# A change to a kernel

A Trainium2 kernel in raw Bass. Each change is traced through the code before it is run; then its result is given, and at the end why.

## The inputs

From the reference program:

~~~python
D_MODEL = 1024
BATCH = 1
SEQ = 512
DEPTH = 2
N_MIXERS = 2
EPS = 1e-6
SSM_EXPAND = 2
SSM_D_INNER = SSM_EXPAND * D_MODEL
SSM_HEAD_DIM = 64
SSM_HEADS = SSM_D_INNER // SSM_HEAD_DIM
SSM_GROUPS = 8
SSM_HEADS_PER_GROUP = SSM_HEADS // SSM_GROUPS
SSM_STATE = 128
SSM_CONV = 4
SSM_CHUNK = 128
SSM_BC_DIM = SSM_GROUPS * SSM_STATE
SSM_CONV_DIM = SSM_D_INNER + 2 * SSM_BC_DIM
SSM_IN_DIM = SSM_D_INNER + SSM_CONV_DIM + SSM_HEADS
ATT_HEAD_DIM = 64
ATT_Q_HEADS = D_MODEL // ATT_HEAD_DIM
ATT_KV_HEADS = 4
ATT_GQA = ATT_Q_HEADS // ATT_KV_HEADS
ATT_WIDTH = ATT_Q_HEADS * ATT_HEAD_DIM
ATT_KV_WIDTH = ATT_KV_HEADS * ATT_HEAD_DIM
ATT_IN_DIM = 2 * ATT_WIDTH + 2 * ATT_KV_WIDTH
WINDOW = 128
ATT_BLOCK = 128
ROPE_THETA = 500000.0
ROPE_DIM = ATT_HEAD_DIM // 4
N_SSM_LAYERS = (DEPTH + 1) // 2
N_ATT_LAYERS = DEPTH // 2
DEPTH_2 = 1
GDN_HEADS = 4
GDN_HEAD_DIM = 128
MLSTM_HEADS = 4
MLSTM_HEAD_DIM = 128
GDN_W = GDN_HEADS * GDN_HEAD_DIM
CONV_WIDTH = 4
GDN_CHUNK = 64
def setup_inputs(seed=0):
    out = dict(first_inputs(seed))
    for name, value in second_inputs(seed + 1).items():
        if name != "x":
            out[name + "_2"] = value
    return out
def setup_inputs(seed=0):
    import zlib
    import numpy as np
    out = dict(_drawn_inputs(seed))
    spreads = {}
    factors = {'att_sinks': 7.412,
     'norm_mix_w_2': 8.0,
     'gdn_norm_w_2': 22.122,
     'mlstm_i_bias_2': 41.374,
     'mlstm_norm_w_2': 64.0,
     'norm_xa_w_2': 22.646,
     'norm_mem_w_2': 22.414,
     'norm_ffn_w_2': 64.0,
     'peer_u_2': 2.676,
     'norm_final_w_2': 32.342}
    for name, (base, spread) in spreads.items():
        noise = np.random.default_rng([zlib.crc32(name.encode()), seed]).standard_normal(out[name].shape)
        drawn = base * np.exp(spread * noise) if base else spread * noise
        out[name] = __import__('jax').numpy.asarray(drawn.astype(out[name].dtype))
    for name, factor in factors.items():
        out[name] = (out[name] * factor).astype(out[name].dtype)
    return out
~~~

## The kernel

This version passes the check below. Parts that the changes do not touch are left out, as marked.

~~~python
from contextlib import ExitStack
import concourse.bass as bass
from concourse import mybir
F32 = mybir.dt.float32
F32R = mybir.dt.float32r
U32 = mybir.dt.uint32
I32 = mybir.dt.int32
ALU = mybir.AluOpType
ACT = mybir.ActivationFunctionType
AX = mybir.AxisListType
P = 128
SEQ = 512
TT = SEQ // P
# ... lines 14 to 20 left out
HEADS, HD = 32, 64
GROUPS, STATE = 8, 128
HPG = HEADS // GROUPS
CONV = 4
XS_T, BC_T = DI // P, GROUPS * STATE // P
CM_T = XS_T + 2 * BC_T
QH, KVH, AD = 16, 4, 64
QW, KVW = QH * AD, KVH * AD
HEAD_ORDER = [8 * a + 4 * b + i for a in range(2) for i in range(4) for b in range(2)]
# ... lines 30 to 32 left out
GH, GD = 4, 128
MH, MD = 4, 128
MEM = 256
XH, XD = 4, 256
# ... lines 37 to 53 left out
        _, per, base = self.turn
        assert self.n == per
        self.turn, self.n = None, base + count * per
class Machine:
# ... lines 58 to 63 left out
        self.banks = [ctx.enter_context(nc.psum_tensor(f"bank{i}", [P, 512], F32)) for i in range(8)]
# ... lines 65 to 73 left out
        self.dve_step = ctx.enter_context(nc.semaphore("dve_step"))
        self.act_step = ctx.enter_context(nc.semaphore("act_step"))
        self.pool_step = ctx.enter_context(nc.semaphore("pool_step"))
        sb = lambda n, s, d=F32: ctx.enter_context(nc.sbuf_tensor(n, s, d))
        self.ident = sb("ident", [P, P])
        self.ones = sb("ones", [P, P])
        self.zero = sb("zero", [P, 1])
        self.upto = sb("upto", [P, P])
        self.after = sb("after", [P, P])
# ... lines 83 to 85 left out
        self.floor = nc.sbuf_base
# ... lines 87 to 95 left out
    def open_parts(self, scope):
        self.parts = scope.enter_context(self.nc.sbuf_tensor(f"w_parts_{self.unit}", [P, 2, 2, UNIT], F32R))
    def at(self, kb, name, shape, dtype=F32):
        return self.nc.alloc_sbuf_tensor_at(name, shape, dtype, offset=self.floor + int(kb * 1024))
    def place_parts(self):
        self.parts = self.at(PARTS_AT, f"w_parts_{self.unit}", [P, 2, 2, UNIT], F32R)
    def steps(self, eng, sem):
        return Steps(eng, sem, self.steps_at.get(id(sem), 0))
    def keep(self, steps):
        self.steps_at[id(steps.sem)] = steps.n
# ... lines 106 to 111 left out
        at = self.ins["col_at"][name] + i
# ... lines 113 to 130 left out
def split_weights(m, pool, n):
# ... lines 132 to 134 left out
    def four(i, first, fresh):
        for s in range(RING):
# ... lines 137 to 141 left out
            high, low = (m.parts[:, s % 2, x, :] for x in range(2))
# ... lines 143 to 151 left out
def split_ahead(m, pool, n, parts=None, pause=None):
    for u in range(m.split, m.split + n):
        high, low = ((m.parts if parts is None else parts)[:, u % 2, x, :] for x in range(2))
# ... lines 155 to 210 left out
class NormTurn:
    def __init__(self, m, c, name, src, turned, gain, tiles, width, banks, kb, kb_diag):
        self.m, self.src, self.turned = m, src, turned
        self.gain, self.tiles, self.width, self.banks = gain, tiles, width, banks
# ... lines 215 to 218 left out
        self.sums_ready, self.mean_ready, self.rstd_ready, self.diag_ready = sem("sums"), sem("mean"), sem("rstd"), sem("diag")
# ... lines 220 to 249 left out
    def scalar_turned(self, act):
        for k in range(self.width // P):
            act.wait_ge(self.turned_in_bank, k + 1)
            act.activation(self.turned[0][:, k, :], self.banks[k % len(self.banks)][:, 0:self.tiles * P], ACT.Copy,
                           scale=self.gain(k)).then_inc(self.high_ready, 1)
# ... lines 255 to 262 left out
        self.sums = m.at(kb, name + "_sums", [P, pieces, TT])
# ... lines 264 to 307 left out
        mm = pe.transpose(self.bank(k)[:, t * P:(t + 1) * P], self.src[:, t, k * P:(k + 1) * P], self.m.ident[:, :])
# ... lines 309 to 328 left out
class PlainOut(Out):
# ... lines 330 to 334 left out
    def tensor(self, pe, before_bank=nothing, beside=nothing):
        def after(ch, kk):
# ... lines 337 to 350 left out
        for ch in range(2):
# ... lines 352 to 373 left out
class NormedOut(Out):
# ... lines 375 to 378 left out
        self.sums = m.at(kb + 4, name + "_sums", [P, 2, TT])
# ... lines 380 to 393 left out
    def vector(self, dve, step):
        st, y = self.stat, self.y
        dve.wait_ge(self.gain_loaded, 16)
        for ch in range(2):
            for t in range(TT):
                here = slice(ch * 512, (ch + 1) * 512)
                dve.wait_ge(self.squared, TT * ch + t + 1)
                last = dve.tensor_tensor(y[:, t, here], self.bank_of(ch, t)[:, :], self.gain_row[:, here], ALU.mult)
# ... lines 402 to 415 left out
    def scalar(self, act):
        for ch in range(2):
            for t in range(TT):
                self.wait(act, ch, t)
                act.activation(self.junk[:, t, ch * 512:(ch + 1) * 512], self.bank_of(ch, t)[:, :], ACT.Square,
                               accum_out=self.sums[:, ch, t:t + 1]).then_inc(self.squared, 1)
# ... lines 422 to 431 left out
def set_up(m):
    nc = m.nc
    with ExitStack() as c:
        const = m.sem(c, "const")
        block = c.enter_context(nc.Block())
        @block.sync
        def _(sp):
            load_tokens(m, sp, 0)
            sp.dma_start(m.cols[:, :], m.ins["cols"]).then_inc(m.cols_loaded, 16)
        @block.gpsimd
        def _(pool):
            pool.memset(m.zero[:, :], 0.0)
            pool.memset(m.ident[:, :], 0.0).then_inc(const, 1)
            pool.memset(m.ones[:, :], 1.0).then_inc(const, 1)
            pool.wait_ge(const, 2)
            pool.affine_select(out=m.ident[:, :], in_=m.ident[:, :], compare_op=ALU.not_equal, fill=1.0, base=0,
                               pattern=[[-1, P]], channel_multiplier=1)
            pool.affine_select(out=m.upto[:, :], in_=m.ones[:, :], compare_op=ALU.is_ge, fill=0.0, base=0,
                               pattern=[[1, P]], channel_multiplier=-1)
            pool.affine_select(out=m.after[:, :], in_=m.ones[:, :], compare_op=ALU.is_gt, fill=0.0, base=0,
                               pattern=[[-1, P]], channel_multiplier=1)
def mamba(m, mem_h):
    nc = m.nc
    with ExitStack() as c:
        sb = lambda n, s, d=F32: c.enter_context(nc.sbuf_tensor(n, s, d))
        dt_raw = sb("ssm_dt_raw", [P, TT, HEADS])
# ... lines 458 to 467 stand in the diff
def convolve(m, dve, step, tiles, u1, taps, bias, row, acc, silu_done, conv_done):
    tap_at = m.ins["col_at"][taps]
    dve.sem_inc(conv_done, 4)
    with dve.Fori(0, tiles // 4) as i:
        step.loop(i, 16)
        for b in range(4):
            tap = lambda n: m.cols[:, bass.ds(i * 16 + (tap_at + 4 * b + n), 1)]
# ... lines 475 to 489 left out
def silu_convolved(act, tiles, conved, acc, silu_done, conv_done):
    act.sem_inc(silu_done, 2)
    with act.Fori(0, tiles // 2) as i:
        for b in range(2):
            act.wait_ge(conv_done, i * 2 + (4 + b + 1))
            act.activation(conved[:, i * 2 + b, :], acc[:, b, :], ACT.Silu).then_inc(silu_done, 1)
def split_small(pool, w, parts, loaded, split):
# ... lines 497 to 499 left out
    pool.tensor_tensor(parts[:, 1, :, :], w[:, :, :], parts[:, 0, :, :], ALU.subtract).then_inc(split, 1)
class SmallOut:
    def __init__(self, m, c, name, width, banks, kb):
        self.m, self.width, self.banks = m, width, banks
# ... lines 504 to 508 left out
    def tensor(self, pe, h):
        wide, turned = self.banks
# ... lines 511 to 521 left out
    def scalar(self, act, dst, rms):
        act.wait_ge(self.done, 1)
        act.activation(self.narrow[0:self.width, :], self.banks[0][0:self.width, :], ACT.Copy).then_inc(self.copied, 1)
# ... lines 525 to 527 left out
def mamba_in(m, z_gate, conved, dt_raw, rows):
    nc, ins = m.nc, m.ins
    ZC = DI // 512
    with ExitStack() as c:
# ... lines 532 to 544 left out
        block = c.enter_context(nc.Block())
        @block.sync
        def _(sp):
            load_tokens(m, sp, 1)
            sp.dma_start(m.ring[:, 0, :], ins["weights"][0]).then_inc(m.w_loaded[0], 16)
            for n in (2, 3):
                load_tokens(m, sp, n)
            stream_weights(m, sp, RING)
            sp.dma_start(raw.w[:, :, :], ins["ssm_w_dt"]).then_inc(raw.loaded, 16)
            for n, name in enumerate(("ssm_dt_bias", "ssm_a_log", "ssm_d")):
                sp.dma_start(rows[:, n, :], m.row(name, HEADS)).then_inc(rows_loaded, 16)
            stream_weights(m, sp, 4 * ZC + CM_T)
            sp.wait_ge(rows_loaded, 48)
        @block.gpsimd
        def _(pool):
            split_weights(m, pool, 4 * ZC + CM_T)
            split_small(pool, raw.w, raw.parts, raw.loaded, raw.split)
# ... lines 562 to 581 left out
        def _(dve):
            step = m.steps(dve, m.dve_step)
            for k in range(DT):
                turn.vector(dve, k)
            rms.vector(dve, step)
            row.vector_diag(dve)
            row.vector(dve, step)
            convolve(m, dve, step, CM_T, u1, "ssm_conv_w", "ssm_conv_b", row.row[:, :], acc, silu_done, conv_done)
            m.keep(step)
        @block.scalar
        def _(act):
            act.wait_ge(m.cols_loaded, 16)
            for k in range(DT):
                turn.scalar(act, k)
            for t in range(TT):
                rms.scalar_piece(act, t, 0, junk[:, t, :])
            rms.scalar(act)
            for ch in range(ZC):
                for t in range(TT):
                    wait_tokens(m, act, u0, DT, TT, z_done, ch, t)
                    act.activation(z_gate[:, t, ch * 512:(ch + 1) * 512], m.banks[4 * (ch % 2) + t][:, :],
# ... lines 603 to 609 stand in the diff
        sb = lambda n, s, d=F32: c.enter_context(nc.sbuf_tensor(n, s, d))
        b_tok = sb("ssm_b_tok", [P, TT, GROUPS * STATE])
        dt = sb("ssm_dt", [P, TT, HEADS])
        dt_end = sb("ssm_dt_end", [P, TT, HEADS])
# ... lines 614 to 619 stand in the diff
        with ExitStack() as cb:
            sem1 = lambda n: m.sem(cb, n)
            turned, by_act, by_dve = sem1("ssm_turned"), sem1("ssm_by_act"), sem1("ssm_by_dve")
            dve_dt, act_dt, pe_dt = sem1("ssm_dve_dt"), sem1("ssm_act_dt"), sem1("ssm_pe_dt")
# ... lines 624 to 635 stand in the diff
            flat = lambda ap: ap[:, :, :].rearrange("p t h -> p (t h)")
            @block.tensor
            def _(pe):
                for j in range(N_TURN):
                    before = j - len(turn_banks)
                    if before >= 0:
                        pe.wait_ge(by_dve if dve_takes(before) else by_act, taken(before))
                    for t in range(TT):
                        mm = pe.transpose(bank_of(j)[:, t * P:(t + 1) * P], conved[:, j, t * P:(t + 1) * P], m.ident[:, :])
                    mm.then_inc(turned, 1)
                    if j == SUMS_AFTER:
# ... lines 647 to 652 stand in the diff
                def copies(first, last):
                    for j in range(first, last):
                        if dve_takes(j):
# ... lines 656 to 670 stand in the diff
                m.keep(step)
            @block.scalar
            def _(act):
                step = m.steps(act, m.act_step)
                def copies(first, last):
                    for j in range(first, last):
                        if not dve_takes(j):
                            act.wait_ge(turned, j + 1)
                            act.activation(place(j), bank_of(j)[:, :].rearrange("p (t n) -> p t n", t=TT), ACT.Copy)\
                               .then_inc(by_act, 1)
                act.wait_ge(dve_dt, 1)
                u = tmp[:, 0, :]
                step(act.activation(u, flat(dt), ACT.Abs))
                step(act.activation(u, u, ACT.Exp, scale=-1.0))
# ... lines 685 to 730 stand in the diff
                def fade_state(i):
                    ch, g = units[i]
                    if ch > 0:
                        pool.wait_ge(y_done, i + 1)
                        here = heads(state[:, g, :])
                        pool.tensor_tensor(here, here, per_head(group(whole[:, ch, :], g), HPG), ALU.mult).then_inc(faded, 1)
                for i in range(LEAD):
                    prepare(i)
# ... lines 739 to 831 stand in the diff
    with ExitStack() as c:
        turned = [m.at(33 + 32 * x, f"ssm_y_{y}", [P, XS_T, SEQ], F32R) for x, y in enumerate(("high", "low"))]
        squares = m.at(H_AT, "ssm_gate_squares", [P, TT, DI])
        h = [m.at(H_AT + 16 * x, f"att_h_{y}", [P, DT, SEQ], F32R) for x, y in enumerate(("high", "low"))]
        m.place_parts()
        kt = XS_T
        sums, extra = m.at(97, "ssm_gate_sums", [P, TT]), m.at(97.0625, "ssm_gate_extra", [P, TT])
        summed = m.sem(c, "ssm_gate_summed")
        gturn = Turn(m, c, "ssm_gturn", z_gate, turned, lambda k: m.col("ssm_gate_norm", k), lambda k: m.banks[LOWER + k % 4])
# ... lines 841 to 847 left out
        block = c.enter_context(nc.Block())
        @block.sync
        def _(sp):
            out.sync(sp)
            stream_weights(m, sp, kt)
            project.sync(sp)
        @block.gpsimd
        def _(pool):
            split_weights(m, pool, kt)
            split_ahead(m, pool, RING, pause=(out.added, TT))
            split_weights(m, pool, project.units - RING)
        @block.tensor
        def _(pe):
            for k in range(kt):
                if k >= 4:
                    pe.wait_ge(gturn.ready, k - 3)
                for t in range(TT):
                    gturn.tensor(pe, k, t)
            out.tensor(pe)
            project.tensor(pe, norm_m)
# ... lines 868 to 881 left out
        def _(act):
            for k in range(kt):
                gturn.scalar(act, k)
            for t in range(TT):
                act.activation(squares[:, t, :], z_gate[:, t, :], ACT.Square, accum_out=sums[:, t:t + 1]).then_inc(summed, 1)
# ... lines 887 to 895 left out
class PlainTurn:
    def __init__(self, m, c, name, src, turned, tiles, width, banks, gain=None):
        self.gain = gain
        self.m, self.src, self.turned, self.tiles, self.width, self.banks = m, src, turned, tiles, width, banks
# ... lines 900 to 916 left out
    def scalar_turned(self, act):
        for k in range(self.width // P):
            act.wait_ge(self.turned_in_bank, k + 1)
            act.activation(self.turned[0][:, k, :], self.banks[k % len(self.banks)][:, 0:self.tiles * P], ACT.Copy,
                           scale=self.gain(k) if self.gain else 1.0)\
               .then_inc(self.high_ready, 1)
    def vector_turned(self, dve):
        for k in range(self.width // P):
            dve.wait_ge(self.high_ready, k + 1)
            bank = self.banks[k % len(self.banks)][:, 0:self.tiles * P]
            if self.gain:
                dve.scalar_tensor_tensor(self.turned[1][:, k, :], bank, self.gain(k), self.turned[0][:, k, :],
                                         ALU.mult, ALU.subtract).then_inc(self.turned_ready, 1)
# ... lines 930 to 932 left out
def attention(m, qk, v, gate, mem_h):
    nc = m.nc
    turned = m.at(73, "att_turned", [P, (QW + KVW) // P, SEQ])
    attention_core(m, qk, v, gate, turned, mem_h)
    m.clear_signals()
class AttentionIn:
# ... lines 939 to 942 left out
        self.units = self.CH * DT // 2
# ... lines 944 to 970 left out
        for ch in range(self.CH):
# ... lines 972 to 984 left out
    def vector(self, dve, step):
# ... lines 986 to 1001 left out
        for part in (c1, c2, c3):
# ... lines 1003 to 1010 left out
        for t in range(TT):
            heads = qk[:, t, :].rearrange("p (h d) -> p h d", d=AD)
# ... lines 1013 to 1021 left out
def attention_core(m, qk, v, gate, turned, mem_h):
# ... lines 1023 to 1025 left out
    with ExitStack() as c:
# ... lines 1027 to 1040 left out
        units = [(n, jj) for n in range(TT) for jj in range(4)]
        N = len(units)
# ... lines 1043 to 1053 left out
        block = c.enter_context(nc.Block())
        @block.sync
        def _(sp):
            sp.dma_start(sinks[:, :], m.row("att_sinks", QH)).then_inc(sink_loaded, 16)
            stream_weights(m, sp, N)
            sp.wait_ge(side_copied, copies_before(max(turn_after)) + 2)
            sp.dma_start(m.kept[0], mem_v[:, :, :].rearrange("p t d -> p (t d)")).then_inc(side_stored, 16)
            sp.wait_ge(side_copied, N + len(turn_after))
            sp.dma_start(m.kept[1], mem_k[:, :, :].rearrange("p k n -> p (k n)")).then_inc(side_stored, 16)
            sp.wait_ge(side_stored, 32)
        @block.gpsimd
        def _(pool):
            pool.memset(mask[:, :], 0.0).then_inc(mask_made, 1)
            pool.wait_ge(mask_made, 1)
            pool.affine_select(out=mask[:, 0:P], in_=mask[:, 0:P], compare_op=ALU.is_gt, fill=1e30, base=0,
                               pattern=[[1, P]], channel_multiplier=-1)
            pool.affine_select(out=mask[:, P:], in_=mask[:, P:], compare_op=ALU.is_ge, fill=1e30, base=0,
                               pattern=[[-1, P]], channel_multiplier=1).then_inc(mask_made, 1)
            split_weights(m, pool, N)
        @block.tensor
        def _(pe):
            def scores(u):
# ... lines 1076 to 1079 left out
                for x in range(2):
                    j = 2 * jj + x
                    for b in range(2):
                        part = slice(64 * b, 64 * b + 64)
# ... lines 1084 to 1098 left out
            def values(u):
# ... lines 1100 to 1103 left out
                halves = halves_of(n)
# ... lines 1105 to 1146 left out
        def _(dve):
            step = m.steps(dve, m.dve_step)
            def least(u):
# ... lines 1150 to 1154 left out
                for b in range(2):
                    bank = m.banks[2 * (u % 2) + b][:, :].rearrange("p (x k) -> p x k", x=2)[:, :, lo:]
                    here = dve.scalar_tensor_tensor(
# ... lines 1158 to 1165 left out
            def weigh(u):
                n, jj = units[u]
                out = o[:, u % 2, :]
                per_head = lambda ap: ap.rearrange("p (h o) -> p h o", o=1).broadcast_to([P, 4, AD])
# ... lines 1170 to 1225 left out
HC_T = 3 * GH + 2 * MH
# ... lines 1227 to 1230 left out
        sb = lambda n, s, d=F32: c.enter_context(nc.sbuf_tensor(n, s, d))
        conved = sb("hyb_conved", [P, HC_T, SEQ])
# ... lines 1233 to 1235 left out
        rows = m.at(121, "hyb_rows", [P, 4, GH])
# ... lines 1237 to 1268 left out
        block = c.enter_context(nc.Block())
        @block.sync
        def _(sp):
            out.sync(sp)
            sp.dma_start(raw.w[:, :, :], ins["hyb_w_small"]).then_inc(raw.loaded, 16)
            for n, name in enumerate(("gdn_dt_bias", "gdn_a_log", "mls_i_bias", "mls_f_bias")):
                sp.dma_start(rows[:, n, :], m.row(name, GH)).then_inc(rows_loaded, 16)
            stream_weights(m, sp, kt + CH * DT // 2 + HC_T)
        @block.gpsimd
        def _(pool):
            split_weights(m, pool, kt)
            split_ahead(m, pool, RING, pause=(out.added, TT))
            split_small(pool, raw.w, raw.parts, raw.loaded, raw.split)
            split_weights(m, pool, CH * DT // 2 + HC_T - RING)
# ... lines 1283 to 1297 left out
        def _(dve):
            step = m.steps(dve, m.dve_step)
            turn.vector_turned(dve)
            out.vector(dve, step)
            row.vector_diag(dve)
            dve.memset(v_one[:, :, :, MD:MD + 1], 1.0)
            row.vector(dve, step)
            convolve(m, dve, step, HC_T, u1, "hyb_conv_w", None, row.row[:, :], acc, silu_done, conv_done)
            dve.wait_ge(rows_loaded, 64)
            m.keep(step)
# ... lines 1308 to 1324 left out
def spread(ap, n):
    return ap.rearrange("p (k o) -> p k o", o=1).broadcast_to([ap.shape[0], ap.shape[1], n])
def again(ap, n):
    return ap.rearrange("p (o k) -> p o k", o=1).broadcast_to([ap.shape[0], n, ap.shape[1]])
def delta_net(m, c, conved, mixed, small, gates, rows, norm):
    nc = m.nc
    sb = lambda n, s, d=F32: c.enter_context(nc.sbuf_tensor(n, s, d))
# ... lines 1332 to 1337 left out
    grow = sb("gdn_grow", [P, TT * GH])
    whole = sb("gdn_whole", [P, TT * GH])
    to_end = sb("gdn_to_end", [P, TT * GH])
    tmp = sb("gdn_tmp", [P, 4, TT * GH])
    sums = sb("gdn_sums", [P, 2, TT * GH])
# ... lines 1343 to 1375 left out
    with ExitStack() as cb:
        sem = lambda n: m.sem(cb, n)
        biased, logged, la_ready, cut_ready, cum_done, cum_read = (
            sem("gdn_biased"), sem("gdn_logged"), sem("gdn_la_ready"), sem("gdn_cut_ready"), sem("gdn_cum_done"),
            sem("gdn_cum_read"))
# ... lines 1381 to 1383 left out
        kk_done, seg_done, exp_ready, w2_ready, w2_turned, far_ready, x1_ready, x1_turned, x2_copied, x2_minus = (
            sem("gdn_kk_done"), sem("gdn_seg_done"), sem("gdn_exp_ready"), sem("gdn_w2_ready"), sem("gdn_w2_turned"),
            sem("gdn_far_ready"), sem("gdn_x1_ready"), sem("gdn_x1_turned"), sem("gdn_x2_copied"), sem("gdn_x2_minus"))
# ... lines 1387 to 1396 left out
        block = cb.enter_context(nc.Block())
# ... lines 1398 to 1504 left out
        def _(dve):
# ... lines 1506 to 1553 left out
            for stage, (_lhs, _rhs, outs) in enumerate(inversion):
                for ch in range(TT):
                    bank = result(stage, ch)
                    for kind, X in outs:
                        if kind == "copy":
                            last = dve.tensor_copy(X[:, ch, :], bank)
                        else:
                            last = dve.scalar_tensor_tensor(per4(X[:, ch, :]), per4(bank), 1.0 if kind == "plus" else -1.0,
# ... lines 1562 to 1620 left out
    state = sb("gdn_state", [P, GH * GD])
# ... lines 1622 to 1624 left out
        w_done, old_done, new_ready, sum_done, new_done, state_ready, out_read = (
            sem("gdn_w_done"), sem("gdn_old_done"), sem("gdn_new_ready"), sem("gdn_state_sum_done"), sem("gdn_new_done"),
            sem("gdn_state_ready"), sem("gdn_out_read"))
        gates.place(W3, far_part)
        block = cb.enter_context(nc.Block())
# ... lines 1630 to 1632 left out
        def _(act):
            for t in range(TT - 1):
                act.wait_ge(out_read, t + 1)
                norm.scalar_squares(act, t, 0)
            gates.scalar_weights(act, m.banks[3])
            act.wait_ge(out_read, TT)
            norm.scalar_squares(act, TT - 1, 0)
# ... lines 1640 to 1695 left out
        self.m, self.small, self.rows = m, small, rows
        sb = lambda n, s: c.enter_context(m.nc.sbuf_tensor(n, s, F32))
        self.W = TT * MH
        self.tmp = sb("mls_tmp", [P, 4, self.W])
# ... lines 1700 to 1702 left out
        self.last = sb("mls_last", [MH, TT])
# ... lines 1704 to 1724 left out
        step(act.activation(u, u, ACT.Exp, scale=-1.0))
    def scalar_log(self, act):
        u = self.tmp[:, 1, :]
        act.activation(u, u, ACT.Ln, bias=1.0).then_inc(self.act_p, 1)
# ... lines 1729 to 1751 left out
        part, at_start, last = self.part, self.at_start, self.last
# ... lines 1753 to 1786 left out
        sb = lambda n, s: c.enter_context(m.nc.sbuf_tensor("hyb_hnorm_" + n, s, F32))
        self.sums, self.stat = sb("sums", [P, 2, TT, GH]), sb("stat", [P, 3, 2, TT, GH])
# ... lines 1789 to 1817 left out
        heads = slice(GH * which, GH * which + GH)
# ... lines 1819 to 1831 left out
        _, here, gate, _ = self.part(t, 0)
        flat = here.rearrange("p h d -> p (h d)")
# ... lines 1834 to 1836 left out
        src, here, gate, _ = self.part(t, 1)
# ... lines 1838 to 1852 left out
    sb = lambda n, s, d=F32: c.enter_context(nc.sbuf_tensor(n, s, d))
# ... lines 1854 to 1857 left out
    state = sb("mls_state", [P, 2, MH, MD + 1])
# ... lines 1859 to 1864 left out
        kv_done, intra_done, inter_done, inter_read, out_read, state_ready = (
            sem("mls_kv_done"), sem("mls_intra_done"), sem("mls_inter_done"), sem("mls_inter_read"), sem("mls_out_read"),
            sem("mls_state_ready"))
        turned, k_ready = sem("mls_turned"), sem("mls_k_ready")
# ... lines 1869 to 1872 left out
        block = cb.enter_context(nc.Block())
# ... lines 1874 to 1955 left out
        def _(pool):
            step = m.steps(pool, m.pool_step)
            for ch in range(TT):
                pool.wait_ge(fade_ready, ch + 1)
                pool.tensor_tensor(fade[:, ch, :, :], fade[:, ch, :, :], again(m.upto[:, :], MH), ALU.mult).then_inc(low_ready, 1)
            for t in range(TT):
                norm.gpsimd_gate(pool, t)
            for t in range(TT - 1):
                norm.gpsimd(pool, step, t, t + 2)
            m.keep(step)
# ... lines 1966 to 2023 left out
        turned = [m.at(90 + 16 * x, f"hyb_turned_{y}", [P, DT, SEQ], F32R) for x, y in enumerate(("high", "low"))]
# ... lines 2025 to 2032 left out
        block = c.enter_context(nc.Block())
        @block.sync
        def _(sp):
            sp.dma_start(v_tok[:, :, :].rearrange("p t d -> p (t d)"), m.kept[0]).then_inc(kept_loaded, 16)
            sp.dma_start(k_ch[:, :, :].rearrange("p k n -> p (k n)"), m.kept[1]).then_inc(kept_loaded, 16)
            stream_weights(m, sp, 2 * DT)
            sp.wait_ge(kept_loaded, 32)
        @block.gpsimd
        def _(pool):
            split_weights(m, pool, 2 * DT)
        @block.tensor
        def _(pe):
            turn.tensor(pe)
            out.tensor(pe)
            for k in range(DT):
                pe.wait_ge(m.w_split, m.unit + 1)
                if k >= 4:
                    pe.wait_ge(q_copied, k - 3)
                column(m, pe, m.unit % RING, h, m.banks[LOWER + k % 4][:, :], out.turn.ready if k == 0 else None)\
                    .then_inc(m.w_used, 1)
                m.unit += 1
        @block.vector
        def _(dve):
            step = m.steps(dve, m.dve_step)
            turn.vector_turned(dve)
            out.vector(dve, step)
            m.keep(step)
        @block.scalar
        def _(act):
            turn.scalar_turned(act)
            out.scalar(act)
            for k in range(DT):
                act.wait_ge(m.w_used, u_q + k + 1)
                act.activation(q_ch[:, k, :], m.banks[LOWER + k % 4][:, :], ACT.Copy).then_inc(q_copied, 1)
# ... lines 2067 to 2076 left out
    units = [(t, pair) for pair in range(XH // 2) for t in range(TT)]
    N = len(units)
# ... lines 2079 to 2085 left out
        scale = m.at(37, "xa_scale", [P, 2, TT])
        high_ready = sem("xa_o_high_ready")
        scores_done, max_ready, exp_done, p_ready, turned, turn_read, out_done = (
            sem("xa_scores_done"), sem("xa_max_ready"), sem("xa_exp_done"), sem("xa_p_ready"), sem("xa_turned"),
            sem("xa_turn_read"), sem("xa_out_done"))
        block = c.enter_context(nc.Block())
        @block.gpsimd
        def _(pool):
            pool.wait_ge(exp_done, N)
            split_ahead(m, pool, AHEAD)
# ... lines 2096 to 2219 left out
    out, at = [], EARLY
# ... lines 2221 to 2252 left out
        self.chosen = m.at(28.75, "peer_chosen", [P, 2, 2, TOPK])
# ... lines 2254 to 2265 left out
    def vector_top(self, dve, step, x, back, between, r0=0, n=2):
# ... lines 2267 to 2316 left out
        step = m.steps(act, m.act_step)
# ... lines 2318 to 2549 left out
        def _(sp):
            stream_weights(m, sp, DT)
            sp.dma_start(gain[0][:, :], m.row("norm_ffn", D)).then_inc(gain_loaded, 16)
            sp.dma_start(queries.keys[:, :, :], ins["peer_keys"]).then_inc(queries.keys_loaded, 16)
            stream_weights(m, sp, HP)
            sp.wait_ge(queries.scores_done, HP)
            sp.dma_start(gain[1][:, :], m.row("norm_ffn", D)).then_inc(gain_loaded, 16)
            sp.wait_ge(m.w_split, all_units)
            experts.sync(sp)
# ... lines 2559 to 2912 left out
~~~

## The check

Each version is built for the chip and then run in the instruction-level simulator with its race detector on. The run must end, and the outputs must be finite and agree with the reference within bounds. A version can fail by a data race, a semaphore race, a deadlock, NaN or inf, wrong values, a read of memory that it has not written, or a refusal by the build. The simulator fills memory that was never written with NaN and refuses most reads of bytes that still belong to an earlier tile.

## Change 1, to the kernel above

~~~diff
--- before.py
+++ after.py
@@ -458,10 +458,11 @@
         rows = sb("ssm_rows", [P, 3, HEADS])
         z_gate = sb("ssm_z_gate", [P, TT, DI])
         with ExitStack() as c2:
+            conved_kb = (nc.sbuf_base - m.floor) / 1024
             conved = c2.enter_context(nc.sbuf_tensor("ssm_conved", [P, CM_T, SEQ], F32))
             mamba_in(m, z_gate, conved, dt_raw, rows)
             xs = c2.enter_context(nc.sbuf_tensor("ssm_xs", [P, TT, DI], F32))
-            mamba_scan(m, z_gate, conved, dt_raw, rows, xs)
+            mamba_scan(m, z_gate, conved, conved_kb, dt_raw, rows, xs)
         buffers = mamba_out_attention_in(m, z_gate, mem_h)
     m.clear_signals()
     return buffers
@@ -603,7 +604,7 @@
                                    ACT.Silu, scale=rms.of(t)).then_inc(z_read, 1)
             silu_convolved(act, CM_T, conved, acc, silu_done, conv_done)
             raw.scalar(act, dt_raw, rms)
-def mamba_scan(m, z_gate, conved, dt_raw, rows, xs):
+def mamba_scan(m, z_gate, conved, conved_kb, dt_raw, rows, xs):
     nc = m.nc
     GW = HPG * HD
     with ExitStack() as c:
@@ -614,6 +615,16 @@
         a = sb("ssm_a", [P, TT, HEADS])
         grow = sb("ssm_grow", [P, TT, HEADS])
         whole = sb("ssm_whole", [P, TT, HEADS])
+        sum_neg = sb("ssm_sum_neg", [P, TT, HEADS])
+        spread_sums = m.at(conved_kb, "ssm_sum_spread", [2 * HEADS, TT, HPG, P], F32R)
+        chosen = m.at(conved_kb + 8, "ssm_chosen", [2 * HEADS, GROUPS, P], F32R)
+        halves = sb("ssm_sum_halves", [2 * HEADS, TT, P], F32R)
+        of_residue = sb("ssm_of_residue", [2 * HEADS, HPG])
+        eye = sb("ssm_eye", [P, P], F32R)
+        not_yet = sb("ssm_not_yet", [P, HPG, P], F32R)
+        NEVER = -(2.0 ** 100)
+        def spread_sum(pool, ch):
+            return pool.tensor_tensor(spread_sums[:, ch, :, :], again(halves[:, ch, :], HPG), spread(of_residue[:, :], P), ALU.mult)
         b_tiles = conved[:, XS_T:XS_T + BC_T, :]
         c_tiles = conved[:, XS_T + BC_T:, :]
         every = lambda ap: ap.rearrange("p (o h) -> p o h", o=1).broadcast_to([P, TT, HEADS])
@@ -624,12 +635,17 @@
             block = cb.enter_context(nc.Block())
             N_TURN = XS_T + BC_T
             tmp = cb.enter_context(nc.sbuf_tensor("ssm_tmp", [P, 3, TT * HEADS], F32))
+            twice = cb.enter_context(nc.sbuf_tensor("ssm_sum_twice", [P, TT, 2, HEADS], F32))
+            of_group = cb.enter_context(nc.sbuf_tensor("ssm_of_group", [2 * HEADS, 3, GROUPS], F32))
+            masks_made, twice_made, sums_turned, high_made, halves_made = (
+                sem1("ssm_masks_made"), sem1("ssm_twice_made"), sem1("ssm_sums_turned"), sem1("ssm_high_made"), sem1("ssm_halves_made"))
             def place(j):
                 dst = xs if j < XS_T else b_tok
                 jj = j if j < XS_T else j - XS_T
                 return dst[:, :, jj * P:(jj + 1) * P]
-            SUMS_AFTER, EXPS_AFTER = 13, 15
-            turn_banks = [m.banks[n] for n in (0, 1, 2, 3, 5, 6, 7)]
+            SUMS_AFTER, EXPS_AFTER, SUMS_TURN_AFTER = 13, 15, 15
+            turn_banks = [m.banks[n] for n in (0, 1, 2, 3, 5, 6)]
+            sums_bank = m.banks[7]
             bank_of = lambda j: turn_banks[j % len(turn_banks)]
             dve_takes = lambda j: j < 4 or j % 2 == 0
             taken = lambda j: sum(dve_takes(n) == dve_takes(j) for n in range(j + 1))
@@ -647,6 +663,22 @@
                         pe.wait_ge(dve_dt, 3)
                         pe.matmul(m.banks[4][:, 0:P], m.upto[:, :], flat(a), start=True, stop=True)
                         pe.matmul(m.banks[4][:, P:2 * P], m.ones[:, :], flat(a), start=True, stop=True).then_inc(pe_dt, 1)
+                    if j == SUMS_TURN_AFTER:
+                        pe.wait_ge(twice_made, 1)
+                        for t in range(TT):
+                            mm = pe.transpose(sums_bank[0:2 * HEADS, t * P:(t + 1) * P],
+                                              twice[:, t, :, :].rearrange("p x h -> p (x h)"), m.ident[:, :])
+                        mm.then_inc(sums_turned, 1)
+            @block.gpsimd
+            def _(pool):
+                pool.tensor_copy(eye[:, :], m.ident[:, :])
+                pool.tensor_scalar(not_yet[:, :, :], again(m.after[:, :], HPG), NEVER, None, ALU.mult)
+                pool.wait_ge(masks_made, 1)
+                pool.wait_ge(turned, TT + 2)
+                pool.tensor_copy(chosen[:, :, :], spread(of_group[:, 2, :], P))
+                pool.wait_ge(halves_made, 1)
+                for ch in range(2):
+                    spread_sum(pool, ch)
             @block.vector
             def _(dve):
                 step = m.steps(dve, m.dve_step)
@@ -656,15 +688,31 @@
                             dve.wait_ge(turned, j + 1)
                             dve.tensor_copy(place(j), bank_of(j)[:, :].rearrange("p (t n) -> p t n", t=TT)).then_inc(by_dve, 1)
                 dve.tensor_tensor(dt[:, :, :], dt_raw[:, :, :], every(rows[:, 0, :]), ALU.add).then_inc(dve_dt, 1)
+                ident = m.ident[0:2 * HEADS, 0:2 * HEADS]
+                dve.tensor_reduce(of_residue[:, :], ident.rearrange("p (m r) -> p r m", r=HPG), AX.X, ALU.add)
+                step(dve.tensor_reduce(of_group[:, 0:2, :].rearrange("p x g -> p (x g)"), ident.rearrange("p (n r) -> p n r", r=HPG),
+                                       AX.X, ALU.add))
+                dve.tensor_tensor(of_group[:, 2, :], of_group[:, 0, :], of_group[:, 1, :], ALU.add).then_inc(masks_made, 1)
                 copies(0, 7)
                 dve.wait_ge(act_dt, 1)
                 step(dve.scalar_tensor_tensor(dt[:, :, :], dt[:, :, :], 0.0,
                                               tmp[:, 0, :].rearrange("p (t h) -> p t h", t=TT), ALU.max, ALU.add))
                 dve.scalar_tensor_tensor(a[:, :, :], dt[:, :, :], -1.0, every(rows[:, 1, :]), ALU.mult, ALU.mult)\
                    .then_inc(dve_dt, 2)
-                copies(7, N_TURN - 4)
+                copies(7, 13)
+                dve.wait_ge(pe_dt, 1)
+                sums = m.banks[4][:, 0:P].rearrange("p (t o h) -> p t o h", t=TT, o=1).broadcast_to([P, TT, 2, HEADS])
+                dve.tensor_copy(twice[:, :, :, :], sums).then_inc(twice_made, 1)
+                copies(13, 17)
+                dve.wait_ge(sums_turned, 1)
+                dve.tensor_copy(halves[:, :, :].rearrange("p t l -> p (t l)"), sums_bank[0:2 * HEADS, :]).then_inc(high_made, 1)
+                copies(17, 19)
+                low = halves[HEADS:, :, :].rearrange("p t l -> p (t l)")
+                dve.wait_ge(high_made, 1)
+                dve.tensor_tensor(low, sums_bank[HEADS:2 * HEADS, :], low, ALU.subtract).then_inc(halves_made, 1)
+                copies(19, N_TURN - 4)
                 dve.wait_ge(act_dt, 2)
-                dve.tensor_tensor(tmp[:, 2, :], m.banks[4][:, P:2 * P], tmp[:, 1, :], ALU.subtract).then_inc(dve_dt, 1)
+                dve.tensor_tensor(tmp[:, 2, :], m.banks[4][:, P:2 * P], flat(sum_neg), ALU.add).then_inc(dve_dt, 1)
                 copies(N_TURN - 4, N_TURN)
                 dve.wait_ge(act_dt, 3)
                 step(dve.tensor_tensor(dt_end[:, :, :], dt[:, :, :], dt_end[:, :, :], ALU.mult))
@@ -685,46 +733,52 @@
                 act.activation(rows[:, 1, :], rows[:, 1, :], ACT.Exp)
                 act.activation(u, u, ACT.Ln, bias=1.0).then_inc(act_dt, 1)
                 copies(0, EXPS_AFTER)
-                act.wait_ge(pe_dt, 1)
+                act.wait_ge(twice_made, 1)
                 act.activation(flat(grow), m.banks[4][:, 0:P], ACT.Exp)
                 act.activation(flat(whole), m.banks[4][:, P:2 * P], ACT.Exp)
-                act.activation(tmp[:, 1, :], m.banks[4][:, 0:P], ACT.Copy).then_inc(act_dt, 1)
+                act.activation(flat(sum_neg), m.banks[4][:, 0:P], ACT.Copy, scale=-1.0).then_inc(act_dt, 1)
                 copies(EXPS_AFTER, N_TURN - 2)
                 act.wait_ge(dve_dt, 4)
                 act.activation(flat(dt_end), tmp[:, 2, :], ACT.Exp).then_inc(act_dt, 1)
                 copies(N_TURN - 2, N_TURN)
                 m.keep(step)
-        x_dt = conved[:, 0:8, :].rearrange("p (b a) n -> p b (a n)", b=2)
-        x_end = conved[:, 8:16, :].rearrange("p (b a) n -> p b (a n)", b=2)
-        cut = sb("ssm_cut", [P, 2, HPG, P])
-        cb_low = sb("ssm_cb_low", [P, 2, P])
+        RING_X = GROUPS
+        x_dt, x_end = (conved[:, n:n + 4, :].rearrange("p a n -> p (a n)").rearrange("p (u w) -> p u w", w=GW) for n in (8, 12))
+        decay = sb("ssm_decay", [P, 2, HPG, P])
         mix = sb("ssm_mix", [P, 2, HPG, P])
         state = sb("ssm_state", [P, GROUPS, GW])
         part = sb("ssm_part", [P, 2, GW])
         units = [(ch, g) for ch in range(TT) for g in range(GROUPS)]
         N = len(units)
-        LEAD = 2
+        LEAD = 3
+        Y_LAG, FINAL_LAG = 2, 3
         with ExitStack() as cb:
             sem1 = lambda n: m.sem(cb, n)
-            cut_ready, seg_done, decay_ready = sem1("ssm_cut_ready"), sem1("ssm_seg_done"), sem1("ssm_decay_ready")
+            seg_done, decay_ready, spread_ready = sem1("ssm_seg_done"), sem1("ssm_decay_ready"), sem1("ssm_spread_ready")
             mix_ready, y_done, y_read, state_ready = sem1("ssm_mix_ready"), sem1("ssm_y_done"), sem1("ssm_y_read"), sem1("ssm_state_ready")
-            faded, old_weighed, skip_added = sem1("ssm_faded"), sem1("ssm_old_weighed"), sem1("ssm_skip_added")
+            faded, old_weighed, skip_added, old_added = (sem1("ssm_faded"), sem1("ssm_old_weighed"), sem1("ssm_skip_added"),
+                                                         sem1("ssm_old_added"))
             cb_done, x_ready, skip_ready = sem1("ssm_cb_done"), sem1("ssm_x_ready"), sem1("ssm_skip_ready")
             block = cb.enter_context(nc.Block())
             heads = lambda ap: ap.rearrange("p (h d) -> p h d", d=HD)
             per_head = lambda ap, n: ap.rearrange("p (h o) -> p h o", o=1).broadcast_to([P, n, HD])
             group = lambda ap, g: ap[:, g * HPG:(g + 1) * HPG]
             wide = lambda g: slice(g * GW, (g + 1) * GW)
+            seg_bank = m.banks[0]
+            cb_bank = lambda i: m.banks[1 + i % 2][:, 0:P]
+            y_bank = lambda i: m.banks[3 + i % 3][:, 0:GW]
+            new_bank = lambda i: m.banks[3 + i % 3][:, GW:]
+            old_bank = lambda i: m.banks[6 + i % 2][:, 0:GW]
             @block.gpsimd
             def _(pool):
                 def prepare(i):
                     ch, g = units[i]
-                    if ch >= 2:
-                        pool.wait_ge(y_done, i - 2 * GROUPS + 1)
+                    if i >= RING_X:
+                        pool.wait_ge(y_done, i - RING_X + 1)
                     x = heads(xs[:, ch, wide(g)])
-                    pool.tensor_tensor(heads(x_dt[:, ch % 2, wide(g)]), x, per_head(group(dt[:, ch, :], g), HPG), ALU.mult)\
+                    pool.tensor_tensor(heads(x_dt[:, i % RING_X, :]), x, per_head(group(dt[:, ch, :], g), HPG), ALU.mult)\
                         .then_inc(x_ready, 1)
-                    pool.tensor_tensor(heads(x_end[:, ch % 2, wide(g)]), x, per_head(group(dt_end[:, ch, :], g), HPG), ALU.mult)\
+                    pool.tensor_tensor(heads(x_end[:, i % RING_X, :]), x, per_head(group(dt_end[:, ch, :], g), HPG), ALU.mult)\
                         .then_inc(x_ready, 1)
                     pool.wait_ge(x_ready, 2 * i + 2)
                     pool.tensor_tensor(x, x, per_head(group(rows[:, 2, :], g), HPG), ALU.mult).then_inc(skip_ready, 1)
@@ -739,93 +793,98 @@
                 for i in range(N):
                     if i + LEAD < N:
                         prepare(i + LEAD)
+                    if i in (1, 3):
+                        spread_sum(pool, 2 + i // 2).then_inc(spread_ready, 1)
                     fade_state(i)
             @block.tensor
             def _(pe):
-                for i in range(N + 1):
+                for i in range(N + Y_LAG):
                     if i < N:
                         ch, g = units[i]
-                        pe.wait_ge(cut_ready, i + 1)
+                        if i >= 1:
+                            pe.wait_ge(decay_ready, i)
+                        if g == 0 and ch >= 2:
+                            pe.wait_ge(spread_ready, ch - 1)
+                        pe.matmul(seg_bank[:, :], eye[:, :], not_yet[:, :, :].rearrange("p r l -> p (r l)"), start=True, stop=False)
+                        pe.matmul(seg_bank[:, :], chosen[:, g, :], spread_sums[:, ch, :, :].rearrange("p r l -> p (r l)"),
+                                  start=False, stop=True).then_inc(seg_done, 1)
+                        at = slice(ch * P, (ch + 1) * P)
                         if i >= 2:
                             pe.wait_ge(mix_ready, i - 1)
-                        pe.matmul(m.banks[i % 2][:, :], m.after[:, :],
-                                  cut[:, i % 2, :, :].rearrange("p h l -> p (h l)"), start=True, stop=True)\
-                          .then_inc(seg_done, 1)
-                        at = slice(ch * P, (ch + 1) * P)
-                        pe.matmul(m.banks[2 + i % 2][:, 0:P], b_tiles[:, g, at], c_tiles[:, g, at],
-                                  start=True, stop=True).then_inc(cb_done, 1)
-                    if i >= 1:
-                        j = i - 1
+                        pe.matmul(cb_bank(i), b_tiles[:, g, at], c_tiles[:, g, at], start=True, stop=True).then_inc(cb_done, 1)
+                    if i >= Y_LAG:
+                        j = i - Y_LAG
                         ch, g = units[j]
                         at = slice(ch * P, (ch + 1) * P)
-                        yb, sbk = m.banks[4 + j % 2], m.banks[6 + j % 2]
                         pe.wait_ge(mix_ready, j + 1)
                         pe.wait_ge(x_ready, 2 * j + 2)
-                        if j >= 2:
-                            pe.wait_ge(y_read, j - 1)
-                            pe.wait_ge(state_ready, j - 1)
+                        if j >= 3:
+                            pe.wait_ge(y_read, j - 2)
+                            pe.wait_ge(state_ready, j - 2)
+                        if ch > 0:
+                            pe.wait_ge(state_ready, j - GROUPS + 1)
                         for r in range(HPG):
-                            h0 = (g * HPG + r) * HD
-                            pe.matmul(yb[:, r * HD:(r + 1) * HD], mix[:, j % 2, r, :], x_dt[:, ch % 2, h0:h0 + HD],
-                                      start=True, stop=True)
+                            pe.matmul(y_bank(j)[:, r * HD:(r + 1) * HD], mix[:, j % 2, r, :],
+                                      x_dt[:, j % RING_X, r * HD:(r + 1) * HD], start=True, stop=True)
                         if ch > 0:
-                            pe.matmul(yb[:, GW:2 * GW], c_tiles[:, g, at], state[:, g, :], start=True, stop=True)
-                        pe.matmul(sbk[:, 0:GW], b_tok[:, ch, g * STATE:(g + 1) * STATE],
-                                  x_end[:, ch % 2, g * GW:(g + 1) * GW], start=True, stop=True).then_inc(y_done, 1)
+                            if j >= GROUPS + 2:
+                                pe.wait_ge(old_weighed, j - GROUPS - 1)
+                            pe.matmul(old_bank(j), c_tiles[:, g, at], state[:, g, :], start=True, stop=True)
+                        pe.matmul(new_bank(j), b_tok[:, ch, g * STATE:(g + 1) * STATE], x_end[:, j % RING_X, :],
+                                  start=True, stop=True).then_inc(y_done, 1)
             @block.scalar
             def _(act):
-                def make_cut(i):
-                    ch, g = units[i]
-                    if i >= 2:
-                        act.wait_ge(seg_done, i - 1)
-                    for r in range(HPG):
-                        h = g * HPG + r
-                        last = act.activation(cut[:, i % 2, r, :], m.upto[:, :], ACT.Copy, scale=a[:, ch, h:h + 1])
-                    last.then_inc(cut_ready, 1)
-                make_cut(0)
-                make_cut(1)
-                for i in range(N):
-                    act.wait_ge(seg_done, i + 1)
-                    act.activation(m.banks[i % 2][:, :], m.banks[i % 2][:, :], ACT.Exp).then_inc(decay_ready, 1)
-                    if i + 2 < N:
-                        make_cut(i + 2)
+                for i in range(N + FINAL_LAG):
+                    if i < N:
+                        ch, g = units[i]
+                        act.wait_ge(seg_done, i + 1)
+                        if i >= 2:
+                            act.wait_ge(mix_ready, i - 1)
+                        for r in range(HPG):
+                            h = g * HPG + r
+                            last = act.activation(decay[:, i % 2, r, :], seg_bank[:, r * P:(r + 1) * P], ACT.Exp,
+                                                  bias=sum_neg[:, ch, h:h + 1])
+                        last.then_inc(decay_ready, 1)
+                    f = i - FINAL_LAG
+                    if f >= GROUPS:
+                        ch, g = units[f]
+                        act.wait_ge(y_done, f + 1)
+                        if f >= GROUPS + 2:
+                            act.wait_ge(old_added, f - GROUPS - 1)
+                        for r in range(HPG):
+                            h = g * HPG + r
+                            last = act.activation(part[:, f % 2, r * HD:(r + 1) * HD],
+                                                  old_bank(f)[:, r * HD:(r + 1) * HD], ACT.Copy, scale=grow[:, ch, h:h + 1])
+                        last.then_inc(old_weighed, 1)
             @block.vector
             def _(dve):
-                step = m.steps(dve, m.dve_step)
-                for i in range(N + 1):
+                for i in range(N + FINAL_LAG):
+                    f = i - FINAL_LAG
+                    if f >= 0:
+                        ch, g = units[f]
+                        y = y_bank(f)
+                        dve.wait_ge(y_done, f + 1)
+                        dve.wait_ge(skip_ready, f + 1)
+                        dve.tensor_tensor(y, y, xs[:, ch, wide(g)], ALU.add).then_inc(skip_added, 1)
                     if i < N:
+                        dve.wait_ge(decay_ready, i + 1)
                         dve.wait_ge(cb_done, i + 1)
-                        step(dve.tensor_tensor(cb_low[:, i % 2, :], m.banks[2 + i % 2][:, 0:P], m.upto[:, :], ALU.mult))
-                        dve.wait_ge(decay_ready, i + 1)
                         if i >= 2:
                             dve.wait_ge(y_done, i - 1)
-                        dve.tensor_tensor(mix[:, i % 2, :, :], m.banks[i % 2][:, :].rearrange("p (h l) -> p h l", h=HPG),
-                                          cb_low[:, i % 2, :].rearrange("p (o l) -> p o l", o=1)
-                                          .broadcast_to([P, HPG, P]), ALU.mult).then_inc(mix_ready, 1)
-                    if i >= 1:
-                        j = i - 1
-                        ch, g = units[j]
-                        yb, sbk = m.banks[4 + j % 2], m.banks[6 + j % 2]
-                        y, old = yb[:, 0:GW], part[:, j % 2, :]
-                        dve.wait_ge(y_done, j + 1)
+                        dve.tensor_tensor(mix[:, i % 2, :, :], decay[:, i % 2, :, :], again(cb_bank(i), HPG), ALU.mult)                           .then_inc(mix_ready, 1)
+                    if f >= 0:
+                        dve.wait_ge(skip_added, f + 1)
                         if ch > 0:
-                            dve.tensor_tensor(heads(old), heads(yb[:, GW:2 * GW]), per_head(group(grow[:, ch, :], g), HPG), ALU.mult)\
-                               .then_inc(old_weighed, 1)
-                        dve.wait_ge(skip_ready, j + 1)
-                        dve.tensor_tensor(y, y, xs[:, ch, wide(g)], ALU.add).then_inc(skip_added, 1)
+                            dve.wait_ge(old_weighed, f - GROUPS + 1)
+                            dve.tensor_tensor(y, y, part[:, f % 2, :], ALU.add).then_inc(old_added, 1)
                         if ch == 0:
-                            dve.tensor_copy(state[:, g, :], sbk[:, 0:GW]).then_inc(state_ready, 1)
+                            dve.tensor_copy(state[:, g, :], new_bank(f)).then_inc(state_ready, 1)
                         else:
-                            dve.wait_ge(faded, j - GROUPS + 1)
-                            dve.tensor_tensor(state[:, g, :], state[:, g, :], sbk[:, 0:GW], ALU.add)\
-                               .then_inc(state_ready, 1)
-                        dve.wait_ge(skip_added, j + 1)
-                        if ch > 0:
-                            dve.wait_ge(old_weighed, j - GROUPS + 1)
-                            step(dve.tensor_tensor(y, y, old, ALU.add))
+                            dve.wait_ge(faded, f - GROUPS + 1)
+                            dve.tensor_tensor(state[:, g, :], state[:, g, :], new_bank(f), ALU.add).then_inc(state_ready, 1)
+                            dve.wait_ge(old_added, f - GROUPS + 1)
                         gated = z_gate[:, ch, wide(g)]
                         dve.tensor_tensor(gated, gated, y, ALU.mult).then_inc(y_read, 1)
-                m.keep(step)
 def mamba_out_attention_in(m, z_gate, mem_h):
     nc, ins = m.nc, m.ins
     qk, v, gate = (m.at(33, "att_qk", [P, TT, QW + KVW]), m.at(53, "att_v", [P, TT, KVW]), m.at(57, "att_gate", [P, TT, QW]))
~~~

### Trace

1. Diff in order.
 - `mamba`: `conved_kb` taken from `nc.sbuf_base` just before `conved` is allocated, then passed on.
 - `mamba_scan` head: new `sum_neg`, `halves`, `of_residue`, `eye`, `not_yet`; `spread_sums` and `chosen` laid over `conved`.
 - First block: new `twice`, `of_group`, five semaphores; six turn banks, bank 7 for sums; new gpsimd body; DVE and ACT sequences rewritten.
 - Second block: `x_dt`/`x_end` become rings of 8; `decay` replaces `cut`, `cb_low` goes; banks become 0 (seg), 1-2 (cb), 3-5 (y, new), 6-7 (old); PE, ACT and DVE loops re-lagged.

2. Overlay. `conved` is [P, 32, 512] F32, 2 KiB a tile. `spread_sums` takes 4·4·128·4 = 8 KiB, tiles 0-3; `chosen` takes 8·128·4 = 4 KiB at +8, tiles 4-5. `x_dt` is tiles 8-11 and `x_end` 12-15: 2048 elements each, 8 units of 256. `b_tiles` starts at tile 16. Nothing overlaps within the scan.

3. Can Pool overwrite tiles before their transposes read them? `pool.wait_ge(turned, TT + 2)` is 6, so transposes 0-5 are complete. `chosen` and chunks 0-1 (tiles 0-1) follow that wait. Chunks 2-3 and the x rings are written in the next block. Closed.

4. Mask contents. `ident` 64×64 as "p (n r) -> p n r" reduced gives 16 columns, p//4 == n; adding the two halves gives (p%32)//4 == g. `of_residue` is p%4 == r. The second reduce passes through `step` before the add reads it; `masks_made` sits on the last DVE instruction. Every row of `chosen`, `of_residue` and `halves` is written under its own name before it is read.

5. Sums. `twice[:, t]` is [128, 2·32]; its transpose fills 64 partitions of bank 7, four column blocks. `halves` takes the rounded copy; after `high_made`, rows 32-63 become bank minus rounded copy. One PSUM input, starts at partition 32 on all operands. So `chosen.T @ spread_sums` gives high + low = cum(l) for head 4g + r. F32R operands meet F32R operands in both seg matmuls, output is the whole bank 0, with start True/False over the same 512 columns.

6. Mask sign. `after` keeps 1 where p − f > 0, so s > l receives −2^100, exact as a power of two; the eye product has only zeros otherwise. Exp with bias `sum_neg[:, ch, h]` gives exp(cum(l) − cum(s)) for s ≤ l and 0 elsewhere. Does dropping `m.upto` from `cb` matter? `decay` already zeroes that half, and the large exponents there are pushed down before Exp, so no inf.

7. First block order. `dve_dt` runs 1, 3, 4; PE waits 3 at j=13, ACT 4. `act_dt` runs 1, 2, 3. j=13 needs unit 7 by ACT, which takes 5, 7, 9, 11, 13 before `twice_made`. DVE has 8, 10, 12 done, then waits `pe_dt`, copies `twice`. PE at j=15 needs ACT's 9, then `twice_made`; j=16 needs DVE's 10. DVE takes 14, 16, then `sums_turned`. j=21 needs ACT's 15, after `twice_made`. j=22 needs 16, j=23 needs 17. No cycle.

8. Bank 4: do ACT and DVE read it together? DVE reads for `twice`; ACT waits `twice_made`; DVE's next read waits `act_dt` 2, on the last of ACT's three reads. The Trainium skill says two engines on one bank and quadrant collide even when both read; these are ordered. Bank 7 is PE then DVE only. The removed `pe_dt` wait on ACT is implied through `twice_made`. `tmp[:, 1, :]` has no reader left.

9. Second block, seg and cb. PE at i waits `decay_ready` i, so ACT has left bank 0. cb(i) in bank 1+i%2 waits `mix_ready` i−1, so unit i−2 is read. `decay[i % 2]` waits the same count; `mix[i % 2]` waits `y_done` i−1, unit i−2. Closed for i=2, 10 and 31.

10. y banks. Unit j=10 goes to bank 4, last used by unit 7: `y_read` ≥ 8 and `state_ready` ≥ 8 cover it. DVE touches it only after `y_done`, which is on the last matmul, and matmuls complete in order. The several start=True matmuls clear bits, not data, and none accumulates later. Old: unit 10 in bank 6 needs unit 8 read, `old_weighed` ≥ 1 = 10−9. `part` at f=10 waits `old_added` ≥ 1, unit 8. These agree.

11. State. Unit 8 reads after `state_ready` ≥ 1. Pool fades after `y_done` 9; DVE adds after `faded` 1. Ring slot of unit 8 waits `y_done` 1. Chunk 2's spread is issued at Pool i=1 and chunk 3's at i=3; PE waits 1 and 2 at ch 2 and 3. (i//2 gives 0 and 1, so chunks 2 and 3.)

12. Deadlock? PE iteration i needs decay(i−1), whose ACT wait is mix(i−3); cb needs mix(i−2), which follows DVE's wait for y(i−5) and y(i−4), both issued by iteration i−2. y(i−2) needs final(i−5), in DVE iteration i−2: it needs weigh(i−5), which follows decay(i−2), and fade(i−5). `old_weighed` for unit i−4 sits in ACT iteration i−1 behind decay(i−1), whose seg was issued. x for i−2 is prepared in Pool iteration i−5, behind fade(i−6). Every dependence points backwards. At the end DVE and ACT reach f=31 at i=34; PE reaches j=31 at i=33.

13. DVE final: `skip_added` is waited before the old add, `old_added` before the gate product. `step` is gone there, and `m.keep(step)` with it; the stored count from the first block remains right. `ch, g, y` are not reassigned between the two f parts.

14. Space: about +5 KiB, −1 KiB for `cb_low`; the total cannot be formed, as the ring lines are left out. `conved_kb` divides bytes by 1024 and returns exactly, as `floor` does elsewhere.

15. Weighing: the riskiest access is Pool's write of `chosen` and the spreads into `conved`, closed by `pool.wait_ge(turned, TT + 2)`. Remaining doubt is the unseen space total and builder rules for the overlay. A pass is forecast.

Verdict before the run: it passes the check (chance of passing: 85 in 100).

### Result

The version passed the check. It also gave the right result on a Trainium2 chip.

## Why change 1 passed

A near version produced NaN or inf:

~~~text
NonfiniteError: dt.float32@bank0_set:[[512, 128], [1, 128]]_acted has 13 nonfinite elements, 0.079345703125%
~~~

From that version to this one:

~~~diff
--- before.py
+++ after.py
@@ -621,7 +621,7 @@
         halves = sb("ssm_sum_halves", [2 * HEADS, TT, P], F32R)
         of_residue = sb("ssm_of_residue", [2 * HEADS, HPG])
-        later = sb("ssm_later", [P, P], F32R)
-        eye_row = sb("ssm_eye_row", [P, HPG, P], F32R)
-        NEG_BIG = -(2.0 ** 100)
+        eye = sb("ssm_eye", [P, P], F32R)
+        not_yet = sb("ssm_not_yet", [P, HPG, P], F32R)
+        NEVER = -(2.0 ** 100)
         def spread_sum(pool, ch):
             return pool.tensor_tensor(spread_sums[:, ch, :, :], again(halves[:, ch, :], HPG), spread(of_residue[:, :], P), ALU.mult)
@@ -672,6 +672,6 @@
             @block.gpsimd
             def _(pool):
-                pool.tensor_scalar(later[:, :], m.after[:, :], NEG_BIG, None, ALU.mult)
-                pool.tensor_copy(eye_row[:, :, :], again(m.ident[:, :], HPG))
+                pool.tensor_copy(eye[:, :], m.ident[:, :])
+                pool.tensor_scalar(not_yet[:, :, :], again(m.after[:, :], HPG), NEVER, None, ALU.mult)
                 pool.wait_ge(masks_made, 1)
                 pool.wait_ge(turned, TT + 2)
@@ -806,5 +806,5 @@
                         if g == 0 and ch >= 2:
                             pe.wait_ge(spread_ready, ch - 1)
-                        pe.matmul(seg_bank[:, :], later[:, :], eye_row[:, :, :].rearrange("p r l -> p (r l)"), start=True, stop=False)
+                        pe.matmul(seg_bank[:, :], eye[:, :], not_yet[:, :, :].rearrange("p r l -> p (r l)"), start=True, stop=False)
                         pe.matmul(seg_bank[:, :], chosen[:, g, :], spread_sums[:, ch, :, :].rearrange("p r l -> p (r l)"),
                                   start=False, stop=True).then_inc(seg_done, 1)
~~~

The most fragile spot is the causal mask put into the exponent. The scan dropped the product with `m.upto`, so every s > l entry must be pushed down before Exp, on the right side of the diagonal. A matmul computes `lhsT.T @ rhs` (skill page).

Here `eye` is stationary and symmetric, so `pe.matmul(seg_bank[:, :], eye[:, :], not_yet...` leaves `not_yet[s, l]` in row s. `m.after` keeps 1 where p − f > 0, so s > l receives `NEVER`. Exp with `bias=sum_neg[:, ch, h:h + 1]` then gives 0 there.

The near version made `later` stationary. Its product is `later[l, s]`, nonzero where l > s. The needed half is masked and s > l is left bare. There `a` is negative, so the sums fall with position and cum(l) − cum(s) is positive. Exp can then overflow.

The message fits. It names `bank0_set`, bank 0 is `seg_bank`, and the pattern `[[512, 128], [1, 128]]` is one 128-column slice, as the Exp loop reads it. 13 of 16384 elements is 0.0793%, likely the largest positive exponents. The message names no line, but the differing lines change only the mask product.

The trace in hindsight. The forecast was right. Step 6 decided it: "s > l receives −2^100" and "Exp with bias" giving 0 elsewhere is exactly what the near version lost. It did not spell out the transposed stationary operand, but with `eye` the result is the same. Step 15 named the overlay write of `chosen` as riskiest, while the near run points to the mask; both are closed.

The recounts agree: six turn banks, `turned` at 6, unit 10 in bank 4 after unit 7, `old_weighed` and `old_added` at 1, last final at i=34.

Step 14 rested on left-out lines for the space total, and step 15 left builder rules for the overlay open. The pass settles both.

To carry over. When a mask is added by a matmul before Exp, write out `lhsT.T @ rhs` by index and check which side of the diagonal gets the large negative value, above all when the later multiplicative mask has been removed.
